# A change to a kernel

A Trainium2 kernel in raw Bass. Each change is traced through the code before it is run; then its result is given, and at the end why.

## The inputs

From the reference program:

~~~python
D_MODEL = 1024
BATCH = 1
SEQ = 256
DEPTH = 1
DEC_BATCH = 8
DEC_SEQ = 1
PAST_LEN = 256
PAGE_SIZE = 128
HEAD_DIM = 64
N_HEADS = D_MODEL // HEAD_DIM
ATTN_WIDTH = N_HEADS * HEAD_DIM
ROT_DIM = HEAD_DIM // 4
ROPE_THETA = 500000.0
MOBA_BLOCK = 256
MOBA_TOPK = 3
Q_CHUNK = 64
SSM_HEAD_DIM = 64
SSM_WIDTH = D_MODEL
SSM_HEADS = SSM_WIDTH // SSM_HEAD_DIM
SSM_GROUPS = 2
D_STATE = 128
CONV_W = 4
SSD_CHUNK = 128
CONV_DIM = SSM_WIDTH + 2 * SSM_GROUPS * D_STATE
MIX_WIDTH = ATTN_WIDTH + SSM_WIDTH
IN_COLS = 3 * ATTN_WIDTH + SSM_WIDTH + CONV_DIM + SSM_HEADS
PEER_HEADS = 8
PEER_NKEYS = 128
PEER_EXPERTS = PEER_NKEYS * PEER_NKEYS
PEER_QDIM = 256
PEER_TOPK = 16
PEER_CHUNK = 256
EPS = 1e-6
NEG_INF = -1e30
kernel_name = 'hybrid_moba_ssd_peer_step'
~~~

The reference program's inputs, by name, type and shape:

~~~text
x_prompt: float32 [1, 256, 1024]
x_sample: float32 [8, 1, 1024]
cache_k: float32 [1, 20, 128, 16, 64]
cache_v: float32 [1, 20, 128, 16, 64]
page_table: int32 [8, 2]
state_conv: float32 [1, 8, 3, 1536]
state_ssm: float32 [1, 8, 16, 64, 128]
g_mix: float32 [1, 1024]
w_in: float32 [1, 1024, 5648]
conv_w: float32 [1, 4, 1536]
conv_b: float32 [1, 1536]
dt_bias: float32 [1, 16]
a_log: float32 [1, 16]
d_skip: float32 [1, 16]
g_attn: float32 [1, 1024]
g_ssd: float32 [1, 1024]
w_out: float32 [1, 2048, 1024]
g_ffn: float32 [1, 1024]
peer_wq: float32 [1, 1024, 2048]
peer_keys: float32 [1, 8, 2, 128, 128]
peer_u: float32 [1, 16384, 1024]
peer_v: float32 [1, 16384, 1024]
g_final: float32 [1024]
~~~

## The kernel

This version passes the check below. Parts that the changes do not touch are left out, as marked.

~~~python
import math
from contextlib import ExitStack
import numpy as np
import concourse.bass as bass
from concourse import mybir
ALU = mybir.AluOpType
ACT = mybir.ActivationFunctionType
F32 = mybir.dt.float32
F32R = mybir.dt.float32r
BF16 = mybir.dt.bfloat16
U32 = mybir.dt.uint32
I32 = mybir.dt.int32
AX_X = mybir.AxisListType.X
P = 128
D = 1024
KD = D // P
TP = 256
NB = 8
NT = TP + NB
TT = TP // P
TILES = TT + 1
HD = 64
# ... lines 23 to 26 left out
ROT = HD // 4
# ... lines 28 to 36 left out
NKEY = 128
# ... lines 38 to 40 left out
SIDE, SPAN = 4, 32
NQ = NB // SIDE
N_IN, N_OUT, N_Q = PROJ, KD * MIXC // KD, 2 * PH
EPS = 1e-6
SCALE = HD ** -0.5
# ... lines 46 to 55 left out
GD = 16
# ... lines 57 to 61 left out
C_ID, C_ONE, C_IOTA, C_LAST, C_ROPS, C_AM, C_CM = np.cumsum([0, P, P, P, NT, NT, 3 * P]).tolist()
# ... lines 63 to 70 left out
def constants():
# ... lines 72 to 74 left out
    half = ROT // 2
# ... lines 76 to 97 left out
def build(nc, t):
    ctx = ExitStack()
    with ctx:
        def sb(name, shape, dt=F32, where=ctx):
            return where.enter_context(nc.sbuf_tensor(name, shape, dt))
        def ps(name, where, shape=(P, 512)):
            return where.enter_context(nc.psum_tensor(name, list(shape), F32))
        stage_sems = []
        def sem(name):
            stage_sems.append(nc.alloc_semaphore(name=name))
            return stage_sems[-1]
# ... lines 109 to 117 left out
        res = sb("res", [P, KD, NT])
        rffn = sb("rffn", [P, NT])
        ig = sb("ig", [P, 3, NT])
        ident = cst[:, C_ID:C_ID + P]
# ... lines 122 to 125 left out
        def chain(eng, name):
            s, n = sem(name), [0]
# ... lines 128 to 172 left out
        with ExitStack() as early:
            ssd = sb("ssd", [P, 2 * TT * GROUPS * P + 4 * TP + 8 * P], where=early)
            bcx = sb("bcx", [P, 2, TP], where=early)
            h0 = sb("h0", [P, P], where=early)
# ... lines 177 to 210 left out
        vtok = part(att, 2 * NT, TT, P)
        sc = part(att, 2 * NT + TP, 2, 3 * P)
        pt = part(att, 2 * NT + TP + 6 * P, 2, 3 * P)
        rr = part(att, 2 * NT + TP, 4, NT)
        cb, btok = part(ssd, 0, TT, GROUPS, P), part(ssd, 4 * P, TT, GROUPS, P)
        dec, wgt, xtok = part(ssd, 8 * P, 2, TP), part(ssd, 12 * P, 2, TP), part(ssd, 16 * P, TT, P)
        eb, cs, xw = part(ssd, 18 * P, 2, P), part(ssd, 20 * P, 2, P), part(ssd, 22 * P, TT, P)
# ... lines 218 to 228 left out
        hd = [ps(f"hd{i}", st) for i in range(2)]
        swb, bcp, xbp, yb = ps("swb", st), ps("bcp", st), ps("xbp", st), ps("yb", st)
# ... lines 231 to 234 left out
        def store(eng, dst, src, n=1):
            outs[0] += n
            return eng.dma_start(dst, src).then_inc(out_done, 16)
        x_in = [sem(f"x_in{n}") for n in range(4)]
        (cst_in, par_in, wdt_in, cmx_in, sel_in, old_in, ptab_in) = map(sem, (
            "cst_in", "par_in", "wdt_in", "cmx_in", "sel_in", "old_in", "ptab_in"))
        squared, summed, var1, root1, normed, pj_copied = map(sem, ("squared", "summed", "var1", "root1", "normed", "pj_copied"))
        dt_ready, dt_a, dt_b, dt_c, dt_d, dec_in, dd_exp, te_in, te_out, acs_ready, tok_ready, tok_copied = map(sem, (
            "dt_ready", "dt_a", "dt_b", "dt_c", "dt_d", "dec_in", "dd_exp", "te_in", "te_out", "acs_ready", "tok_ready",
            "tok_copied"))
        conv_done, silu_done, convs_done, silus_done, cb_ready, cb_copied, dd_done, dds_done, xdt_done, bc_ready, bc_copied, bc_kept, bc_in = map(
            sem, ("conv_done", "silu_done", "convs_done", "silus_done", "cb_ready", "cb_copied", "dd_done", "dds_done",
                  "xdt_done", "bc_ready", "bc_copied", "bc_kept", "bc_in"))
        hs_full = [sem(f"hs_full{s}") for s in range(HS)]
        hs_out = [sem(f"hs_out{s}") for s in range(HS)]
        decayed, fed, st_done, ys_done = map(sem, ("decayed", "fed", "st_done", "ys_done"))
        acs_kept, bcx_in, x_turned, x_copied, xw_ready, d_ready, eb_ready, e_ready, w_ready, hb_ready, h0_copied, h1_done, y_ready, y_done = map(
            sem, ("acs_kept", "bcx_in", "x_turned", "x_copied", "xw_ready", "d_ready", "eb_ready", "e_ready", "w_ready", "hb_ready",
                  "h0_copied", "h1_done", "y_ready", "y_done"))
        sw_free, qk_ready, s_ready, maxed, expd, p_ready, p_turned, pt_copied, o_ready, o_copied = map(sem, (
            "sw_free", "qk_ready", "s_ready", "maxed", "expd", "p_ready", "p_turned", "pt_copied", "o_ready",
            "o_copied"))
        page_full = [sem(f"page_full{s}") for s in range(NS)]
        (page_used, picked, zeroed, q_spread, own_ready, own_copied, max6, exp6, sel6_in, pt6_ready, pts_ready, cleared6, diffs6, rates6, fe_ready, spread6,
         v6_ready, v6_masked, att_s) = map(sem, (
             "page_used", "picked", "zeroed", "q_spread", "own_ready", "own_copied", "max6", "exp6", "sel6_in",
             "pt6_ready", "pts_ready", "cleared6", "diffs6", "rates6", "fe_ready", "spread6", "v6_ready", "v6_masked", "att_s"))
        pre_s, pre_p, pre_l = map(sem, ("pre_s", "pre_p", "pre_l"))
        sums_read, o_hi, o_lo, o_used, mix_hi, mix_lo = map(sem, (
            "sums_read", "out_hi", "out_lo", "out_used", "mix_hi", "mix_lo"))
        raw_o = ring[:].rearrange("p s k n -> p (s k n)").rearrange("p (r n) -> p r n", r=RAW)
        (z_done, gated, sq_s, sum_s, var_s, root_s, mixed_s, sq_p, sum_p, var_p, root_p, mixed_p, sq_l, sum_l, var_l, root_l,
         mixed_l, res_done) = map(sem, (
# ... lines 268 to 272 left out
        with nc.Block() as block:
            @block.sync
            def _(sp):
                for n in range(4):
                    sp.dma_start(res[:, 2 * n:2 * n + 2], t["x"][:, 2 * n:2 * n + 2]).then_inc(x_in[n], 16)
# ... lines 278 to 351 left out
                for j in range(SIDE):
                    sp.dma_start(sel6[j * SPAN:j * SPAN + NH], t["sel"]).then_inc(sel6_in, 16)
# ... lines 354 to 368 left out
            def _(pool):
                pool.wait_ge(dds_done, 1)
                pool.wait_ge(xdt_done, 1)
                for c in range(KD):
                    s, g = c % HS, c * GROUPS // KD
                    pool.wait_ge(hs_full[s], 16 * (c // HS) + 16)
                    for h in range(HALF, NB + HALF, HALF):
                        b = slice(h - HALF, h)
                        dec = nc.gpsimd.tensor_tensor(hs[:, s, b], hs[:, s, b], dds[:, c, 0, b].unsqueeze(2).broadcast_to([P, HALF, P]),
# ... lines 378 to 381 left out
                    for h in range(HALF, NB + HALF, HALF):
                        b = slice(h - HALF, h)
# ... lines 384 to 388 left out
                    for h in range(HALF, NB + HALF, HALF):
                        b = slice(h - HALF, h)
# ... lines 391 to 399 left out
            def _(pe):
                opened(pe, *ring_used)
                pe.wait_ge(cst_in, 16)
                for k in range(KD):
                    pe.wait_ge(squared, k // 2 + 1)
                    mm = nc.tensor.matmul(hd[0][:, 0:NT], ones, sq[:, k], start=(k == 0), stop=(k == KD - 1))
                mm.then_inc(summed, 1)
                pe.wait_ge(wdt_in, 16)
                for k in range(KD):
                    pe.wait_ge(normed, k + 1)
                    mm = nc.tensor.matmul(hd[1][0:NH, 0:NT], wdt[:, k], xn[:, k], start=(k == 0), stop=(k == KD - 1))
# ... lines 411 to 419 left out
                def scores(c):
# ... lines 421 to 426 left out
                    for j in range(2):
                        nc.tensor.transpose(hd[j][:, 3 * P:4 * P], proj[:, V0 + c, j * P:(j + 1) * P], ident)
                    for q0, q1, k1, at in ((0, P, P, 0), (P, TP, TP, P)):
                        for j in range(2):
                            r = slice(j * HD, (j + 1) * HD)
                            mm = nc.tensor.matmul(hd[j][:, at:at + k1], proj[r, Q0 + c, q0:q1], proj[r, K0 + c, 0:k1], start=True, stop=True)
                            if q0:
                                mm.then_inc(s_ready, 1)
                def turn_probs(c):
                    for j in range(2):
                        pe.wait_ge(p_ready, 2 * c + j + 1)
                        for n in range(3):
# ... lines 439 to 450 stand in the diff
                    else:
                        pe.wait_ge(h1_done, c)
                    pe.wait_ge(silu_done, 5 + c)
                    for k in range(TT):
                        mm = nc.tensor.transpose(xbp[:, k * P:(k + 1) * P], proj[:, X0 + c, k * P:(k + 1) * P], ident)
                    mm.then_inc(x_turned, 1)
                def ends(c):
                    g = c * GROUPS // KD
                    pe.wait_ge(xw_ready, c + 1)
                    for k in range(TT):
                        mm = nc.tensor.matmul(xbp[:, TP + k * P:TP + (k + 1) * P], btok[:, k, g], xw[:, k], start=True, stop=True)
# ... lines 462 to 477 stand in the diff
                    if i == 4:
                        pe.wait_ge(acs_ready, 1)
                        for k in range(TT):
                            for j, src in enumerate((acs, dth, dtw[:, 4])):
                                at = (k * 3 + j) * NH
                                mm = nc.tensor.transpose(yb[:, at:at + NH], src[:, k * P:(k + 1) * P], cst[0:NH, C_ID:C_ID + NH])
# ... lines 484 to 490 left out
                    if i == 6:
                        pe.wait_ge(silu_done, 4)
                        for k in range(TT):
                            for g in range(GROUPS):
                                tk = slice(k * P, (k + 1) * P)
                                at = (k * GROUPS + g) * P
                                nc.tensor.matmul(bcp[:, at:at + P], proj[:, B0 + g, tk], proj[:, C0 + g, tk], start=True, stop=True)
                                mm = nc.tensor.transpose(xbp[:, at:at + P], proj[:, B0 + g, tk], ident)
# ... lines 499 to 501 left out
                        for n, at in enumerate((B0, B0 + 1, C0, C0 + 1)):
                            mm = nc.tensor.transpose(hd[0][0:NB, n * P:(n + 1) * P], proj[:, at, TP:NT], ident)
# ... lines 504 to 517 left out
                def batch_in(n):
                    for j in range(SIDE):
                        page = n * SIDE + j
                        pe.wait_ge(page_full[page % NS], 16 * (page // NS) + 16)
                def key_batch(n):
                    q, g = n // NPG, n % NPG
                    batch_in(n)
                    for c in range(KD):
                        for j in range(SIDE):
                            mm = nc.tensor.matmul((swb, yb)[q][j * SPAN:j * SPAN + NH, g * P:(g + 1) * P],
                                                  q6[:, q * SIDE + j, c * NH:(c + 1) * NH],
                                                  pages[:, (n * SIDE + j) % NS, c * P:(c + 1) * P], start=(c == 0), stop=(c == KD - 1))
                    mm.then_inc(page_used, SIDE)
                def turn_sample_probs(q):
                    pe.wait_ge(exp6, q + 1)
                    for g in range(NPG):
                        mm = nc.tensor.transpose(hd[1][:, (q * NPG + g) * P:(q * NPG + g + 1) * P], p6[:, q, g * P:(g + 1) * P], ident)
                    mm.then_inc(pt6_ready, 1)
                def value_batch(n):
                    q, g = n // NPG, n % NPG
                    pe.wait_ge(pts_ready, q + 1)
                    batch_in(NQ * NPG + n)
# ... lines 540 to 544 left out
                    mm.then_inc(page_used, SIDE)
# ... lines 546 to 553 left out
                pe.wait_ge(cleared6, 1)
# ... lines 555 to 573 left out
                nc.tensor.matmul(hd[0][:, 0:TP], ones, sq_att[:, 0, 0:TP], start=True, stop=True).then_inc(sum_p, 1)
# ... lines 575 to 594 left out
                def spread_rates():
                    pe.wait_ge(fe_ready, 2 * NQ)
                    pe.wait_ge(sel6_in, 16 * SIDE)
# ... lines 598 to 601 left out
                def late_sums():
                    pe.wait_ge(var_p, 1)
                    pe.wait_ge(pre_l, 1)
                    nc.tensor.matmul(hd[0][:, 0:NB], ones, rr[:, 3, 0:NB], start=True, stop=True).then_inc(sum_l, 1)
# ... lines 606 to 626 left out
            def _(act):
# ... lines 628 to 632 left out
                for n in range(4):
                    act.wait_ge(x_in[n], 16)
                    nc.scalar.activation(sq[:, 2 * n:2 * n + 2], res[:, 2 * n:2 * n + 2], ACT.Square).then_inc(squared, 1)
                act.wait_ge(var1, 1)
                nc.scalar.activation(rstd[:, 0], rstd[:, 0], ACT.Sqrt).then_inc(root1, 1)
# ... lines 638 to 649 left out
                def exps(c):
                    for j in range(2):
                        act.wait_ge(maxed, 2 * c + j + 1)
                        nc.scalar.activation(sc[:, j, 0:P], sc[:, j, 0:P], ACT.Exp, bias=stat[:, j, 0:1], scale=SCALE,
                                             accum_out=stat[:, j, 2:3])
                        nc.scalar.activation(sc[:, j, P:3 * P], sc[:, j, P:3 * P], ACT.Exp, bias=stat[:, j, 1:2],
                                             scale=SCALE, accum_out=stat[:, j, 3:4]).then_inc(expd, 1)
# ... lines 657 to 664 left out
                def probs_out(c):
                    for j in range(2):
                        act.wait_ge(p_turned, 2 * c + j + 1)
                        nc.scalar.copy(pt[:, j], hd[j][:, 0:3 * P]).then_inc(pt_copied, 1)
                def attended(c):
                    for j in range(2):
                        r = slice(j * HD, (j + 1) * HD)
                        act.wait_ge(o_ready, 2 * c + j + 1)
                        nc.scalar.copy(mix[r, c, 0:TP], hd[j][r, 0:TP]).then_inc(o_copied, 1)
                copy(0)
                act.wait_ge(dt_a, 1)
                nc.scalar.activation(dtw[:, 2], dtw[:, 1], ACT.Exp, scale=-1.0).then_inc(dt_b, 1)
# ... lines 677 to 694 left out
                for i in range(6, CONV_CH):
                    copy(i)
                    silu(i - 1)
                    if i == 7:
                        act.wait_ge(bc_ready, 1)
                        nc.scalar.copy(brow.rearrange("b a n -> b (a n)"), hd[0][0:NB]).then_inc(bc_copied, 1)
                silu(CONV_CH - 1)
                silu_samples(1)
                for c in range(KD):
# ... lines 704 to 712 left out
                    nc.scalar.copy(h0[:], xbp[:, TP:TP + P]).then_inc(h0_copied, 1)
# ... lines 714 to 716 left out
                def sample_exps(b):
                    act.wait_ge(hs_out[0], 16 * (KD // HS))
                    act.wait_ge(max6, b + 1)
                    nc.scalar.activation(p6[:, b], (swb, yb)[b][:, 0:PAST], ACT.Exp, bias=s6[:, 1, b:b + 1], scale=SCALE,
                                         accum_out=s6[:, 2, b:b + 1]).then_inc(exp6, 1)
# ... lines 722 to 729 left out
                nc.scalar.activation(sq_att[:, :, 0:TP], mix[:, 0:KD, 0:TP], ACT.Square).then_inc(sq_p, 1)
# ... lines 731 to 733 left out
                nc.scalar.activation(sq_ssd[:], mix[:, KD:MIXC], ACT.Square).then_inc(sq_s, 1)
                act.wait_ge(diffs6, 2)
                nc.scalar.activation(s6[:, 4:6], s6[:, 4:6], ACT.Exp, scale=SCALE).then_inc(rates6, 1)
                act.wait_ge(var_s, 1)
                nc.scalar.activation(rr[:, 1:3], rr[:, 1:3], ACT.Sqrt).then_inc(root_s, 1)
                act.wait_ge(var_p, 1)
                nc.scalar.activation(rr[:, 0, 0:TP], rr[:, 0, 0:TP], ACT.Sqrt).then_inc(root_p, 1)
# ... lines 741 to 756 left out
                nc.scalar.activation(sq_att[:, :, TP:NT], mix[:, 0:KD, TP:NT], ACT.Square).then_inc(sq_l, 1)
                out_high(6, 11)
                act.wait_ge(var_l, 1)
                nc.scalar.activation(rr[:, 0, TP:NT], rr[:, 0, TP:NT], ACT.Sqrt).then_inc(root_l, 1)
# ... lines 761 to 765 left out
            def _(dve):
                own = sem("c_own")
# ... lines 768 to 777 left out
                for j in range(2):
                    nc.vector.memset(pick[j * HD:(j + 1) * HD].rearrange("p c h -> p (c h)")[:, j::NH + 2], 1.0).then_inc(picked, 1)
# ... lines 780 to 784 left out
                for k in range(KD):
                    nc.vector.scalar_tensor_tensor(out=xn[:, k], in0=res[:, k], scalar=par[:, P_GMIX + k:P_GMIX + k + 1],
# ... lines 787 to 815 left out
                link(nc.vector.tensor_scalar(x, hd[1][0:NH, 0:NT], par[0:NH, P_DTB:P_DTB + 1], None, ALU.add))
# ... lines 817 to 841 left out
                nc.vector.tensor_tensor(w[:, 0:TP], ab[:, 0:TP], dth[:, 0:TP], ALU.mult).then_inc(acs_ready, 1)
                conv(3)
                conv_samples(0)
                conv(4)
                dve.wait_ge(tok_ready, 1)
                nc.vector.tensor_copy(tokh[:].rearrange("p k j h -> p (k j h)"), yb[:, 0:TT * 3 * NH]).then_inc(tok_copied, 1)
                dve.wait_ge(dd_done, 1)
# ... lines 849 to 854 stand in the diff
                dve.wait_ge(cmx_in, 16)
                for k in range(TT):
                    at = k * GROUPS * P
                    nc.vector.tensor_tensor(cb[:, k], bcp[:, at:at + GROUPS * P].rearrange("p (g t) -> p g t", g=GROUPS),
                                            cmask.unsqueeze(1).broadcast_to([P, GROUPS, P]), ALU.mult).then_inc(cb_copied, 1)
                    nc.vector.tensor_copy(btok[:, k], xbp[:, at:at + GROUPS * P].rearrange("p (g t) -> p g t", g=GROUPS)
                                          ).then_inc(cb_copied, 1)
# ... lines 862 to 864 left out
                def ssd_in(c):
                    dve.wait_ge(x_turned, c + 1)
                    nc.vector.tensor_copy(xtok[:].rearrange("p k f -> p (k f)"), xbp[:, 0:TP]).then_inc(x_copied, 1)
                    dve.wait_ge(x_copied, c + 1)
                    for k in range(TT):
                        te = tokh[:, k, 2, 2 * c:2 * c + 2].unsqueeze(2).broadcast_to([P, 2, HD])
                        ins = nc.vector.tensor_tensor(xw[:, k].rearrange("p (j f) -> p j f", j=2),
                                                      xtok[:, k].rearrange("p (j f) -> p j f", j=2), te, ALU.mult)
# ... lines 873 to 879 left out
                def ssd_weights(c):
                    g = c * GROUPS // KD
                    for j in range(2):
                        dve.wait_ge(e_ready, 2 * c + j + 1)
                        for k in range(TT):
                            nc.vector.scalar_tensor_tensor(out=wgt[:, j, k * P:(k + 1) * P], in0=dec[:, j, k * P:(k + 1) * P],
# ... lines 886 to 888 left out
                        ins = nc.vector.tensor_tensor(cs[:, j], eb[:, j], proj[:, C0 + g, P:TP], ALU.mult)
                    ins.then_inc(w_ready, 1)
                def ssd_state(c):
                    dve.wait_ge(h0_copied, c + 1)
                    for j in range(2):
                        f = slice(j * HD, (j + 1) * HD)
                        ins = nc.vector.scalar_tensor_tensor(out=h1[:, c, f], in0=h0[:, f], scalar=eb[:, j, P - 1:P],
                                                             in1=xbp[:, TP + P + j * HD:TP + P + (j + 1) * HD],
                                                             op0=ALU.mult, op1=ALU.add)
                    ins.then_inc(h1_done, 1)
                def ssd_out(c):
                    dve.wait_ge(y_ready, c + 1)
                    for j in range(2):
                        r = slice(j * HD, (j + 1) * HD)
                        ins = nc.vector.scalar_tensor_tensor(out=mix[r, c + KD, 0:TP], in0=proj[r, c + X0, 0:TP],
                                                             scalar=par[r, P_DSK + c:P_DSK + c + 1], in1=yb[r, j * TP:(j + 1) * TP],
# ... lines 905 to 969 left out
                def sample_max(q):
                    dve.wait_ge(page_used, SIDE * NPG * (q + 1))
# ... lines 972 to 974 left out
                nc.vector.tensor_copy(s6[:, 3], pj[0][:, 0:NQ]).then_inc(own_copied, 1)
# ... lines 976 to 982 left out
                def probs_kept(q):
                    dve.wait_ge(pt6_ready, q + 1)
                    nc.vector.tensor_copy(pt6[:, q].rearrange("p g n -> p (g n)"), hd[1][:, q * PAST:(q + 1) * PAST]).then_inc(pts_ready, 1)
# ... lines 986 to 988 left out
                def sample_rates():
                    dve.wait_ge(exp6, NQ)
# ... lines 991 to 1015 left out
                dve.wait_ge(pt_copied, 2 * KD)
                dve.wait_ge(o_ready, 2 * KD)
                for n, bank in enumerate(pj):
                    nc.vector.tensor_scalar(rr[:, 1 + n], bank[:, 0:NT], GROUPS / D, EPS, ALU.mult, ALU.add).then_inc(sums_read, 1)
# ... lines 1020 to 1032 left out
                def mix_low(at, n, to, cols):
                    dve.wait_ge(mix_hi, at)
                    k = slice(4 * n, 4 * n + 4)
                    return nc.vector.tensor_tensor(to[:, :, cols], mix[:, k, cols], mixr[:, k, cols].bitcast(F32), ALU.subtract)
                lows = [mixr[:, MIXC:MIXC + 4], mixs, mixr[:, MIXC + 4:MIXC + 8], mixr[:, MIXC + 8:MIXC + 12]]
                sample_factors()
                for n in (2, 3):
                    mix_low(n - 1, n, lows[n], slice(0, NT)).then_inc(mix_lo, 1)
                def values_kept(q):
                    dve.wait_ge(page_used, N_PAGES - (NQ - 1 - q) * SIDE * NPG)
                    dve.wait_ge(hs_out[1 + q], 16 * (KD // HS))
                    for m, bank in enumerate(o6_bank[q]):
                        nc.vector.tensor_tensor(part(v6[:, q], m * 4 * P, NH // 2, HD), part(bank, 0, NH // 2, HD),
                                                head_of[:, m * NH // 2:(m + 1) * NH // 2].unsqueeze(2).broadcast_to([P, NH // 2, HD]),
                                                ALU.mult).then_inc(v6_masked, 1)
                values_kept(0)
                for n in (0, 1):
                    mix_low(n + 3, n, lows[n], slice(0, TP)).then_inc(mix_lo, 1)
# ... lines 1051 to 1053 left out
                link(nc.vector.tensor_copy(fe6, part(hd[1], KD * NB, KD, 2, NB)))
                dve.wait_ge(v6_ready, NQ)
                link(nc.vector.tensor_tensor(o6[:], proj[:, V0:V0 + KD, TP:NT], fe6[:, :, 1], ALU.mult),
                     nc.vector.tensor_tensor(tmp6, part(hd[1], 0, KD, NB), fe6[:, :, 0], ALU.mult))
# ... lines 1058 to 1061 left out
                link(nc.vector.tensor_scalar(rr[:, 0, TP:NT], hd[0][:, 0:NB], 1.0 / D, EPS, ALU.mult, ALU.add))
# ... lines 1063 to 1071 left out
                for n in (0, 1):
                    mix_low(5, n, lows[n], slice(TP, NT)).then_inc(mix_lo, 1)
                for d in range(KD):
                    i = 6 + d if d < 6 else 2 * d + 1
                    dve.wait_ge(o_used, 2 * i + 2)
                    nc.vector.tensor_tensor(res[:, d, :], res[:, d, :], out_bank[d][:, 0:NT], ALU.add).then_inc(res_done, 1)
# ... lines 1078 to 1082 left out
        LATE = NKEY - R0
        with ExitStack() as s8:
            split = sb("split", [P, 2, KD, NT], F32R, where=s8)
            acts = sb("acts", [P, NKEY, TP], where=s8)
            hl = sb("hl", [P, HL, 2, PIECE], F32R, where=s8)
            av = sb("av", [P, 2, TG, P], where=s8)
            bv = sb("bv", [P, 2, TG, BW], where=s8)
            bkey = sb("bkey", [P, BR, BW // BR + 2], where=s8)
            gtmp = sb("gtmp", [P, 2, TP], where=s8)
            warm = sb("warm", [P, 1], where=s8)
# ... lines 1093 to 1099 stand in the diff
            rows8 = part(head, 0, NB, D)
            xb, prod = part(head, NB * D, 2, D), part(head, (NB + 2) * D, D)
            gfin, y10 = part(head, (NB + 3) * D, D), part(head, (NB + 4) * D, TILES, D)
            sqd = part(head, (NB + 4 + TILES) * D, D)
            tail = acts[:, R0:NKEY].rearrange("p r n -> p (r n)")
            spot = [0]
            def view(*shape):
# ... lines 1107 to 1116 left out
            keys = view(2 * PH, NKEY)
            qst = view(RING, NT)
            scp = view(2 * PH, TT, NKEY)
            scs = view(2 * PH, NKEY)
            scs2 = view(2, NKEY)
            rest = view(TT, 2, NKEY)
# ... lines 1123 to 1137 left out
            bank = [ps(f"bank{i}", s8) for i in range(8)]
            qb, scb, tb = bank[4:8], bank[2:4], bank[4:6]
            s8b, stb = bank[0], bank[1]
            ub, rb, acc, smp = bank[0:2], bank[2:4], bank[4:8], bank[0:2]
            akey = bank[7][:, 0:P]
            sib = [part(bank[6], 0, 2, PH + 1, TOPK), part(bank[7], P, 2, PH + 1, TOPK)]
            scaled, sq8_done, sum8, var8, root8, sumt, srep_done, roott = map(sem, (
                "scaled", "sq8_done", "sum8", "var8", "root8", "sumt", "srep_done", "roott"))
            (keys_in, cleared, xn_done, x_split, sm_moved, found_done, exp8, sub8, g_done, back, turned8,
             ig_done, key_laid) = map(sem, (
                 "keys_in", "cleared", "xn_done", "x_split", "sm_moved", "found_done", "exp8", "sub8",
                 "g_done", "back", "turned8", "ig_done", "key_laid"))
            (xst_ready, xst_done, eidx_done, dot_done, gelu_s, wz_zero, wz_done, smp_done, gfin_in, acc_done, sq10, var10, root10,
             y_done, lo_dve, x_kept) = map(sem, (
                 "xst_ready", "xst_done", "eidx_done", "dot_done", "gelu_s", "wz_zero", "wz_done", "smp_done",
                 "gfin_in", "acc_done", "sq10", "var10", "root10", "y10_done", "lo_dve", "x_kept"))
            q_hi, q_lo, q_used, x_hi, pre8 = map(sem, ("q_hi", "q_lo", "q_used", "x_hi", "pre8"))
            q_copied = [sem(f"q_copied{i}") for i in range(RING)]
            sc_ready = [sem(f"sc_ready{i}") for i in range(2)]
            sc_copied = [sem(f"sc_copied{i}") for i in range(2)]
# ... lines 1158 to 1163 stand in the diff
            base, freed = (N_IN + N_OUT) // RING, N_IN // RING
            order = [("q", 0), ("q", 1), ("s", 0), ("q", 2), ("s", 1), ("q", 3), ("s", 2), ("s", 3)]
            with nc.Block() as block:
                @block.sync
                def _(sp):
                    sp.dma_start(keys, t["keys"]).then_inc(keys_in, 16)
# ... lines 1170 to 1194 left out
                    def v_piece(g, r):
                        return t["v_rows"][bass.ds(g * GRP + r // 2, 1)].rearrange("a p n -> p (a n)")[:, r % 2 * (D // 2):(r % 2 + 1) * (D // 2)]
# ... lines 1197 to 1211 left out
                    for b in range(NB):
# ... lines 1213 to 1216 left out
                        if b >= 2:
                            sp.wait_ge(dot_done, b - 1)
                        sp.dma_start(xb[:, b % 2], t["x_rows"][b:b + 1].broadcast_to([P, D])).then_inc(x_in8[b % 2], 16)
                        if b == 1:
                            v_stream(GS + 2, GD + 2)
                        if b >= 2:
# ... lines 1223 to 1233 stand in the diff
                    def low(piece, r):
                        pool.wait_ge(hi_done, piece + 1)
                        nc.gpsimd.tensor_tensor(hl[:, r % HL, 1], raw[:, r], hl[:, r % HL, 0].bitcast(F32),
                                                ALU.subtract).then_inc(lo_done, 1)
                    def v_lows(first, end):
                        with pool.Fori(first, end) as i:
                            for r in LO_P:
                                low(i * RAW + (N_U + r), r)
                    def gather(b, rows):
                        nc.gpsimd.indirect_dma_start(rows8[:, b], None, rows, bass.IndirectOffsetOnAxis(ap=eidx[:, b:b + 1], axis=0)
                                                     ).then_inc(rows_in[b], 16)
# ... lines 1245 to 1270 left out
                def _(pe):
# ... lines 1272 to 1275 left out
                    def turn_samples():
                        pe.wait_ge(xn_done, 2)
                        pe.wait_ge(roott, 2)
                        for k in range(KD):
                            nc.tensor.transpose(smp[k // 4][0:NB, k % 4 * P:(k % 4 + 1) * P], xs[:, k, TP:NT], ident
# ... lines 1281 to 1288 left out
                    def scaled_tile(t, s):
                        pe.wait_ge(x_split, 3)
                        for a in range(2):
                            n = 2 * (t - RING) + a
                            pe.wait_ge(q_hi, n + 1)
                            for kind, (m, x) in enumerate(((0, 0), (0, 1), (1, 0))):
# ... lines 1295 to 1329 left out
                    def up(turn, j, wait=True):
                        out = ub[j % 2][:, 0:TP]
                        if wait:
                            pe.wait_ge(gelu_done, turn * 4 + (j - 1))
                        for a in range(2):
                            r = 2 * j + a
                            pe.wait_ge(hi_done, turn * RAW + (r + 1))
                            for n, (m, x) in enumerate(((0, 0), (0, 1), (1, 0))):
# ... lines 1338 to 1352 left out
                    def down(g, p, last=False):
                        for s in range(GRP):
                            pe.wait_ge(wg_done, g * GRP + (s + 1))
                            for half in range(2):
                                r = 2 * s + half
# ... lines 1358 to 1360 left out
                                for a, m in ((0, 0), (1, 0), (0, 1)):
# ... lines 1362 to 1366 left out
                                    for k in range(TT):
                                        mm = nc.tensor.matmul(acc[2 * k + half][:], split[:, p, 2 * s + a, k * P:(k + 1) * P],
                                                              hl[:, r % HL, m], start=False, stop=False)
                                mm.then_inc(used, 1)
                    def last_chunk(p):
# ... lines 1372 to 1375 left out
                        for k in range(TT):
                            for half in range(2):
                                for a, m in ((0, 0), (1, 0), (0, 1)):
                                    mm = nc.tensor.matmul(acc[2 * k + half][:], split[:, p, 2 * s + a, k * P:(k + 1) * P],
                                                          hl[:, (2 * s + half) % HL, m], start=False, stop=(m == 1))
                                mm.then_inc(acc_done, 1)
                    def residual(out, rows, at):
                        for k in range(KD):
# ... lines 1384 to 1397 stand in the diff
                    for j in range(4):
                        up(0, j, wait=j > 1)
                    with pe.Fori(1, R0 // 4) as i:
                        for j in range(4):
                            up(i, j)
                    pe.wait_ge(found_done, 4)
                    pe.wait_ge(g_done, 2)
                    pe.wait_ge(back, 16 * PH)
                    for n in range(3):
                        if n == 2:
                            pe.wait_ge(ig_done, 1)
                        for k in range(TT):
                            nc.tensor.transpose(tb[n % 2][:, k * P:(k + 1) * P],
                                                found[:, n, k, 0:PH].rearrange("p h k -> p (h k)"), ident)
# ... lines 1412 to 1419 left out
                    for k in range(TT):
                        residual(acc[2 * k:2 * k + 2], P, k * P)
# ... lines 1422 to 1429 left out
                def _(act):
# ... lines 1431 to 1437 left out
                    for k in range(KD):
                        nc.scalar.activation(sq8[:, k], res[:, k], ACT.Square).then_inc(sq8_done, 1)
# ... lines 1440 to 1445 left out
                    for i in range(N_Q // RING):
                        for kind, s in order:
                            b = s % 2
                            if kind == "q":
# ... lines 1450 to 1461 left out
                                if i == 0 and s == 1:
# ... lines 1463 to 1465 left out
                                    nc.scalar.activation(rffn[:], rffn[:], ACT.Sqrt).then_inc(root8, 1)
                                if i == N_Q // RING - 1 and s == 2:
                                    for half in range(2):
                                        act.wait_ge(xst_ready, 4 * half + 4)
                                        nc.scalar.copy(xst[:, half * (D // 2):(half + 1) * (D // 2)], smp[half][0:NB]).then_inc(xst_done, 1)
# ... lines 1471 to 1474 left out
                            else:
# ... lines 1476 to 1479 left out
                                if i == 0 and s == 0:
                                    for half in range(2):
                                        k = slice(half * KD // 2, (half + 1) * KD // 2)
                                        act.wait_ge(xn_done, half + 1)
# ... lines 1484 to 1491 left out
                    def gelu(row):
# ... lines 1493 to 1502 left out
                        ins.then_inc(gelu_done, 1)
                    def keep(m):
                        act.wait_ge(g_out, m + 1)
                        nc.scalar.copy(acts[:, R0 + m + 1:NKEY, m * TG:(m + 1) * TG].rearrange("p c t -> p t c"),
                                       rb[m % 2][:].rearrange("p (t c) -> p t c", t=TG)[:, :, R0 + m + 1:NKEY]).then_inc(g_kept, 1)
                    for row in range(NKEY):
# ... lines 1509 to 1526 left out
                    for g in range(NG):
                        for n in range(RAW):
                            piece = N_U + HL + g * RAW + n
                            if piece < NPIECE:
                                high(piece)
                            if n < GRP and g < NG - 1:
                                weighted_high(g + 1, n)
# ... lines 1534 to 1544 stand in the diff
                    act.wait_ge(sq10, 2)
                    for n, (k, half) in enumerate(((0, 0), (0, 1), (1, 0), (1, 1))):
                        act.wait_ge(acc_done, n + 1)
                        nc.scalar.activation(prod[:, 0:D // 2], acc[2 * k + half][:], ACT.Square, accum_out=ss[:, k, half:half + 1]
                                             ).then_inc(sq10, 1)
                        act.wait_ge(sq10, n + 3)
                        if half:
                            act.wait_ge(var10, k + 2)
                            nc.scalar.activation(rs10[:, k:k + 1], rs10[:, k:k + 1], ACT.Sqrt).then_inc(root10, 1)
                @block.vector
                def _(dve):
                    for k in range(KD):
                        nc.vector.tensor_scalar(xn[:, k], res[:, k], par[:, P_GFFN + k:P_GFFN + k + 1], None, ALU.mult
# ... lines 1558 to 1574 left out
                    link(nc.vector.tensor_scalar(rffn[:], s8b[:, 0:NT], 1.0 / D, EPS, ALU.mult, ALU.add))
                    nc.vector.reciprocal(rffn[:], rffn[:]).then_inc(var8, 1)
                    def split_x():
# ... lines 1578 to 1581 left out
                        for half in range(2):
                            k = slice(half * KD // 2, (half + 1) * KD // 2)
                            nc.vector.tensor_tensor(xs[:, k], xn[:, k], rffn[:].unsqueeze(1).broadcast_to([P, KD // 2, NT]), ALU.mult
                                                    ).then_inc(xn_done, 1)
                        for half in range(2):
                            k = slice(half * KD // 2, (half + 1) * KD // 2)
                            dve.wait_ge(xn_done, half + 1)
                            dve.wait_ge(x_hi, half + 1)
# ... lines 1590 to 1643 left out
                    for n in range(3):
                        dve.wait_ge(turned8, n + 1)
                        nc.vector.tensor_copy(ig[:, n], tb[n % 2][:, 0:NT]).then_inc(ig_done, 1)
# ... lines 1647 to 1650 left out
                    nc.vector.memset(wz[:], 0.0).then_inc(wz_zero, 1)
                    def one_hots(m):
# ... lines 1653 to 1657 left out
                        for j in range(TG):
                            at = m * TG + j
                            hot = nc.vector.tensor_scalar(bv[:, m % 2, j], bkey[:, :, 0:BW // BR], ig[:, 0, at:at + 1],
                                                          ig[:, 2, at:at + 1], ALU.is_equal, ALU.mult)
                        hot.then_inc(g_b, 1)
                    def weigh(m):
                        dve.wait_ge(g_mm, m + 1)
                        dve.wait_ge(gelu_done, R0 + m + 1)
# ... lines 1666 to 1668 left out
                    def finish(row):
                        cut = TG * min(row - R0, NTG)
                        dve.wait_ge(gelu_done, row + 1)
# ... lines 1672 to 1692 left out
                    def dot(b):
                        dve.wait_ge(rows_in[b], 16)
                        dve.wait_ge(x_in8[b % 2], 16 * (b // 2) + 16)
                        link(nc.vector.tensor_tensor(prod, rows8[:, b], xb[:, b % 2], ALU.mult))
                        nc.vector.tensor_reduce(hdot[:, 0, b:b + 1], prod, AX_X, ALU.add).then_inc(dot_done, 1)
                        dve.wait_ge(dot_done, b + 1)
                    def norm(k, rows, n):
                        dve.wait_ge(sq10, n)
                        link(nc.vector.tensor_tensor(rs10[0:rows, k:k + 1], ss[0:rows, k, 0:1], ss[0:rows, k, 1:2], ALU.add))
                        link(nc.vector.tensor_scalar(rs10[0:rows, k:k + 1], rs10[0:rows, k:k + 1], 1.0 / D, EPS, ALU.mult, ALU.add))
                        nc.vector.reciprocal(rs10[0:rows, k:k + 1], rs10[0:rows, k:k + 1]).then_inc(var10, 1)
                    def scale(k, rows, n, out):
                        dve.wait_ge(gfin_in, 16)
                        dve.wait_ge(root10, n)
                        for half in range(2):
                            at = slice(half * (D // 2), (half + 1) * (D // 2))
                            nc.vector.scalar_tensor_tensor(out=y10[0:rows, k, at], in0=out[half][0:rows], scalar=rs10[0:rows, k:k + 1],
                                                           in1=gfin[0:rows, at], op0=ALU.mult, op1=ALU.mult).then_inc(y_done, 1)
# ... lines 1711 to 1713 left out
                    with dve.Fori(0, GD // 2) as i:
# ... lines 1715 to 1717 left out
                            low(i * 2 + p, 1)
                    for g in range(GD, NG):
                        low(g, 0)
                        if GD <= g < GD + NB:
                            dot(g - GD)
                        if g < NG - 1:
# ... lines 1724 to 1737 stand in the diff
                    scale(1, P, 3, acc[2:4])
def kernel(**inputs):
    import concourse.bacc as _bacc
    from concourse.bass_utils import run_bass_kernel_spmd as _run
    x = {k: np.asarray(v) for k, v in inputs.items()}
    n_pool = x["cache_k"].shape[1]
# ... lines 1744 to 1749 left out
    w_mix = tiles(w_in[:, :PROJ * P]).reshape(N_IN, P, D)[turn]
    turn = [2 * d + 1 for d in range(6)] + [2 * d for d in range(6)] + [13, 12, 15, 14]
    w_out = tiles(x["w_out"][0]).reshape(KD, P, 2, D).transpose(0, 2, 1, 3).reshape(N_OUT, P, D)[turn]
    cst, sel = constants()
    par = np.zeros((P, P_ALL), np.float32)
    for at, v in ((P_GMIX, col(x["g_mix"][0])), (P_CB, col(x["conv_b"][0])), (P_DSK, col(np.repeat(x["d_skip"][0], HD))),
# ... lines 1756 to 1760 left out
    ins = {
# ... lines 1762 to 1764 left out
        "w_ring": np.concatenate([w_mix, w_out, tiles(x["peer_wq"][0]).reshape(N_Q, P, D)]),
        "keys": x["peer_keys"][0].reshape(2 * PH, NKEY, P).transpose(2, 0, 1),
# ... lines 1767 to 1769 left out
        "cache_k": x["cache_k"][0].reshape(n_pool, PAGE, KD, P).transpose(0, 3, 2, 1).reshape(n_pool, P, D),
        "cache_v": x["cache_v"][0].reshape(n_pool, PAGE, D),
        "uv": x["peer_u"][0].reshape(NKEY, P, 2, KD // 2, P).transpose(0, 2, 4, 3, 1).reshape(-1, P, PIECE),
        "u_rows": x["peer_u"][0].reshape(NKEY * P, D),
        "v_rows": x["peer_v"][0].reshape(NKEY, P, D),
        "g_fin": np.broadcast_to(x["g_final"], (P, D)),
    }
    outs = {"y_out": (NT, D), "k_out": (P, KD, NT), "v_out": (P, KD, NT), "conv_p": (P, CONV_CH, CONV_W - 1),
# ... lines 1778 to 1787 left out
    t["x_rows"] = nc.dram_tensor("x_rows", (NB, D), F32, kind="Internal").ap()
# ... lines 1789 to 1793 left out
    tok = {n: np.asarray(r[f"out_{n}"]).transpose(2, 1, 0).reshape(NT, D) for n in ("k_out", "v_out")}
    tok["y_out"] = np.asarray(r["out_y_out"])
    heads = lambda a: (a[:TP].reshape(1, 1, TP, NH, HD), a[TP:].reshape(1, NB, 1, NH, HD))
# ... lines 1797 to 1805 left out
~~~

## The check

Each version is built for the chip and then run in the instruction-level simulator with its race detector on. The run must end, and the outputs must be finite and agree with the reference within bounds. A version can fail by a data race, a semaphore race, a deadlock, NaN or inf, wrong values, a read of memory that it has not written, or a refusal by the build. The simulator fills memory that was never written with NaN and refuses most reads of bytes that still belong to an earlier tile. The race detector takes semaphore waits and drains, with what follows from them, as order. Queue order serves between TensorE's matmuls and transposes, except in the row-tile case below; on another engine it does not order a compute instruction's write after an earlier compute instruction's read, whatever the distance. It also counts as data races, when nothing orders them, two engines on one PSUM bank and 32-partition quadrant, reads included; two matmuls from different row tiles of one tiling mode into one bank and quadrant; and two Pool instructions in which different Q7 cores both read or both write the same 16 partitions, the cores being counted from each operand's start partition. A wait on an engine's compute instruction covers its earlier compute instructions. Most reads of SBUF or PSUM bytes last written under another tensor's name are refused, padding included.

## Change 1, to the kernel above

~~~diff
--- before.py
+++ after.py
@@ -439,12 +439,15 @@
                             mm = nc.tensor.transpose(hd[j][:, n * P:(n + 1) * P], sc[:, j, n * P:(n + 1) * P], ident)
                         mm.then_inc(p_turned, 1)
                 def attend(c):
-                    for j in range(2):
-                        pe.wait_ge(pt_copied, 2 * c + j + 1)
-                        nc.tensor.matmul(hd[j][:, 0:P], vtok[:, 0], pt[:, j, 0:P], start=True, stop=True)
-                        nc.tensor.matmul(hd[j][:, P:TP], vtok[:, 0], pt[:, j, P:2 * P], start=True, stop=False)
-                        nc.tensor.matmul(hd[j][:, P:TP], vtok[:, 1], pt[:, j, 2 * P:3 * P], start=False, stop=True
-                                         ).then_inc(o_ready, 1)
+                    for n, (k, at) in enumerate(((0, 0), (0, P), (1, P))):
+                        for j in range(2):
+                            r = slice(j * HD, (j + 1) * HD)
+                            if n == 0:
+                                pe.wait_ge(pt_copied, 2 * c + j + 1)
+                            mm = nc.tensor.matmul(hd[j][r, at:at + P], vtok[:, k, r], pt[:, j, n * P:(n + 1) * P],
+                                                  start=(n < 2), stop=(n != 1))
+                            if n == 2:
+                                mm.then_inc(o_ready, 1)
                 def expand(c):
                     if c == 0:
                         pe.wait_ge(cb_copied, 2 * TT)
@@ -462,16 +465,16 @@
                     mm.then_inc(hb_ready, 1)
                 def mixed(c):
                     if c == 0:
-                        pe.wait_ge(tok_copied, 1)
+                        pe.wait_ge(cleared6, 2)
                     else:
                         pe.wait_ge(y_done, c)
                     pe.wait_ge(w_ready, c + 1)
                     pe.wait_ge(h0_copied, c + 1)
-                    for j in range(2):
-                        at = j * TP
-                        nc.tensor.matmul(yb[:, at:at + P], xtok[:, 0], wgt[:, j, 0:P], start=True, stop=True)
-                        nc.tensor.matmul(yb[:, at + P:at + TP], xtok[:, 1], wgt[:, j, P:TP], start=True, stop=False)
-                        mm = nc.tensor.matmul(yb[:, at + P:at + TP], h0[:], cs[:, j], start=False, stop=True)
+                    for n, k in enumerate((0, 1, 1)):
+                        for j in range(2):
+                            r, at = slice(j * HD, (j + 1) * HD), j * TP + k * P
+                            mm = nc.tensor.matmul(yb[r, at:at + P], h0[:, r] if n == 2 else xtok[:, k, r],
+                                                  cs[:, j] if n == 2 else wgt[:, j, k * P:(k + 1) * P], start=(n < 2), stop=(n != 1))
                     mm.then_inc(y_ready, 1)
                 for i in range(CONV_CH):
                     tile(i)
@@ -849,6 +852,8 @@
                 nc.vector.tensor_copy(dds[:].rearrange("p c a b -> p (c a b)"), swb[:, 0:KD * 2 * NB]).then_inc(dds_done, 1)
                 dve.wait_ge(dds_done, 1)
                 nc.vector.memset(swb[:], 0.0).then_inc(cleared6, 1)
+                dve.wait_ge(tok_copied, 1)
+                nc.vector.memset(yb[:], 0.0).then_inc(cleared6, 1)
                 conv(5)
                 conv(6)
                 dve.wait_ge(cb_ready, 1)
@@ -1093,7 +1098,7 @@
             xst = sb("xst", [NB, D], where=s8)
             eidx = sb("eidx", [P, NB], I32, where=s8)
             hdot = sb("hdot", [P, 2, NB], where=s8)
-            wz = sb("wz", [P, NB, NB], where=s8)
+            wz = sb("wz", [P, NB, NQ], where=s8)
             ss = sb("ss", [P, TILES, 2], where=s8)
             rs10 = sb("rs10", [P, TILES], where=s8)
             head = acts[:].rearrange("p r n -> p (r n)")
@@ -1158,6 +1163,7 @@
             raw_full = [sem(f"raw_full{i}") for i in range(RAW)]
             (hi_done, lo_done, used, gelu_done, g_b, g_mm, g_out, g_kept, row_done, wg_hi, wg_done) = map(sem, (
                 "hi_done", "lo_done", "piece_used", "gelu_done", "g_b", "g_mm", "g_out", "g_kept", "row_done", "wg_hi", "wg_done"))
+            smp_zero = sem("smp_zero")
             rows_in = [sem(f"rows_in{b}") for b in range(NB)]
             x_in8 = [sem(f"x_in8{b}") for b in range(2)]
             LO_P = [r for r in range(RAW) if r not in LO_V]
@@ -1223,11 +1229,15 @@
                             v_stream(GD + b, GD + b + 1)
                     v_stream(GD + NB, NG)
                     for n in range(2 * TT + 2):
-                        k, half = (TT, n) if n < 2 else ((n - 2) // 2, n % 2)
-                        rows = NB if k == TT else P
+                        half = n % 2
+                        cols = slice(half * (D // 2), (half + 1) * (D // 2))
                         sp.wait_ge(y_done, n + 1)
-                        store(sp, t["y_out"][k * P:k * P + rows, half * (D // 2):(half + 1) * (D // 2)],
-                              y10[0:rows, k, half * (D // 2):(half + 1) * (D // 2)])
+                        if n < 2:
+                            for j in range(SIDE):
+                                store(sp, t["y_out"][TP + j:NT:SIDE, cols], y10[j * SPAN:j * SPAN + NQ, TT, cols])
+                        else:
+                            k = (n - 2) // 2
+                            store(sp, t["y_out"][k * P:(k + 1) * P, cols], y10[:, k, cols])
                     sp.wait_ge(out_done, 16 * outs[0])
                 @block.gpsimd
                 def _(pool):
@@ -1384,14 +1394,20 @@
                             nc.tensor.matmul(out[k // 4][0:rows, k % 4 * P:(k % 4 + 1) * P], res[:, k, at:at + rows], ident,
                                              start=(k % 4 == 0), stop=False)
                     def samples():
-                        pe.wait_ge(gelu_done, NKEY)
-                        residual(smp, NB, TP)
-                        pe.wait_ge(wz_done, 1)
-                        for b in range(NB):
-                            pe.wait_ge(rows_in[b], 32)
+                        pe.wait_ge(smp_zero, 2)
+                        for k in range(KD):
+                            for j in range(SIDE):
+                                nc.tensor.matmul(smp[k // 4][j * SPAN:j * SPAN + NQ, k % 4 * P:(k % 4 + 1) * P], res[:, k, TP + j:NT:SIDE], ident,
+                                                 start=(k % 4 == 0), stop=False)
+                        pe.wait_ge(wz_done, 2)
+                        for q in range(NQ):
                             for half in range(2):
-                                mm = nc.tensor.matmul(smp[half][0:NB], wz[:, b], rows8[:, b, half * (D // 2):(half + 1) * (D // 2)],
-                                                      start=False, stop=(b == NB - 1))
+                                for j in range(SIDE):
+                                    b = q * SIDE + j
+                                    if half == 0:
+                                        pe.wait_ge(rows_in[b], 32)
+                                    mm = nc.tensor.matmul(smp[half][j * SPAN:j * SPAN + NQ], wz[:, b],
+                                                          rows8[:, b, half * (D // 2):(half + 1) * (D // 2)], start=False, stop=(q == NQ - 1))
                         mm.then_inc(smp_done, 1)
                     pe.wait_ge(roott, 2)
                     pe.wait_ge(xst_done, 2)
@@ -1534,11 +1550,11 @@
                         if g == GX + 1:
                             act.wait_ge(smp_done, 1)
                             for half in range(2):
-                                nc.scalar.activation(sqd[0:NB, half * (D // 2):(half + 1) * (D // 2)], smp[half][0:NB], ACT.Square,
-                                                     accum_out=ss[0:NB, TT, half:half + 1]).then_inc(sq10, 1)
+                                nc.scalar.activation(sqd[:, half * (D // 2):(half + 1) * (D // 2)], smp[half][:], ACT.Square,
+                                                     accum_out=ss[:, TT, half:half + 1]).then_inc(sq10, 1)
                         if g == GX + 2:
                             act.wait_ge(var10, 1)
-                            nc.scalar.activation(rs10[0:NB, TT:TT + 1], rs10[0:NB, TT:TT + 1], ACT.Sqrt).then_inc(root10, 1)
+                            nc.scalar.activation(rs10[:, TT:TT + 1], rs10[:, TT:TT + 1], ACT.Sqrt).then_inc(root10, 1)
                         if g == GD + NB:
                             act.wait_ge(dot_done, NB)
                             nc.scalar.activation(hdot[:, 1], hdot[:, 0], ACT.Gelu).then_inc(gelu_s, 1)
@@ -1724,14 +1740,20 @@
                             parts(g + 1, 1 - g % 2)
                         low(g, 1)
                         if g == GX + 1:
-                            norm(TT, NB, 2)
+                            norm(TT, P, 2)
                         if g == GX + 2:
-                            scale(TT, NB, 1, smp)
+                            scale(TT, P, 1, smp)
+                        if g == GD + NB:
+                            dve.wait_ge(gelu_done, NKEY)
+                            for bank_s in smp:
+                                nc.vector.memset(bank_s[:], 0.0).then_inc(smp_zero, 1)
                         if g == GD + NB + 1:
                             dve.wait_ge(gelu_s, 1)
                             dve.wait_ge(wz_zero, 1)
-                            nc.vector.tensor_tensor(wz[:].rearrange("p a b -> p (a b)")[:, ::NB + 1], hdot[:, 1], ig[:, 2, TP:NT], ALU.mult
-                                                    ).then_inc(wz_done, 1)
+                            for q in range(NQ):
+                                b = slice(q * SIDE, (q + 1) * SIDE)
+                                nc.vector.tensor_tensor(wz[:, b, q], hdot[:, 1, b], ig[:, 2, TP + q * SIDE:TP + (q + 1) * SIDE], ALU.mult
+                                                        ).then_inc(wz_done, 1)
                     norm(0, P, 4)
                     scale(0, P, 2, acc[0:2])
                     norm(1, P, 6)
~~~

### Trace

1. Hunks in order.
- `attend`: loops swapped; outputs narrowed to `hd[j][r, at:at+P]`, stationary `vtok[:, k, r]`; sems `pt_copied`, `o_ready`.
- `mixed`: first wait `tok_copied 1` becomes `cleared6 2`; outputs narrowed to `yb[r, ...]`.
- DVE: wait `tok_copied`, memset of `yb`, second `cleared6` increment.
- `wz` becomes [P, 8, 2]; new `smp_zero`.
- SP: sample rows of `y_out` stored by four strided DMAs per half.
- `samples`: `gelu_done` wait replaced by `smp_zero 2`; sample q*4+j lands at `smp` partition j*32+q.
- ACT Square and Sqrt, DVE `norm` and `scale` widened to 128 partitions.
- DVE memsets of `smp` at g == GD+NB = 24; `wz` written in two parts.

2. `attend` flags. n=0: k=0, columns 0:128, start True, stop True. n=1: k=0, columns 128:256, start True, stop False. n=2: k=1, columns 128:256, start False, stop True, moving `pt[:, j, 256:384]`. Each j has its own bank, so n=2 adds onto n=1. `o_ready` gains 2 per c, j=0 first: c=0 gives 1, 2; c=7 gives 15, 16, as `attended` expects with `2*c+j+1`. `attended` reads only `hd[j][r, 0:TP]`, all written. All matmuls have K=128 from partition 0, so there is a single row tile.

3. Does `vtok` get read earlier than before? The first read is still the j=0, n=0 matmul behind `pt_copied >= 2c+1`. The j=1 writes to `hd[1]` follow `pt_copied >= 2c+2`, which also covers ACT's read of `hd[1][:, 0:384]`. At `o_ready` = 2c+1 ACT reads `hd[0]` while PE writes `hd[1]`, a different bank. The last reads of `vtok` and `pt` sit in the matmul that gives 2c+2, as before.

4. `mixed` flags within one bank. j=0 writes partitions 0:64 at columns 0 and 128; j=1 writes partitions 64:128 at 256 and 384. Order: n0j0, n0j1, n1j0 (start), n1j1 (start), n2j0, n2j1. Does n1j1's start clear j=0's bits? The Trainium skill, "PSUM — Partial Sum Buffer", states that the clear covers the bank only on the quadrants the matmul writes; j=1 writes quadrants 2-3, so n2j0 still accumulates. `ssd_out` reads `yb[r, j*TP:(j+1)*TP]`, exactly the written block.

5. The `yb` memset. It follows `dve.wait_ge(tok_copied, 1)`, which orders it after DVE's read of `yb`; that read followed `tok_ready`, the PE transposes. `mixed(0)` waits `cleared6 >= 2`, met only by both memsets. The older `pe.wait_ge(cleared6, 1)` comes later in PE's program, after PE has waited for 2. Both increments come from one engine's FIFO queue, so value 1 means the `swb` memset. The memset exists because `sample_exps` reads `yb[:, 0:PAST]` on all partitions while `key_batch` writes 16 of each 32 and `mixed` no longer fills partitions 64:128 of columns 0:256; it supplies zeros there. The neighbour `conv(5)` has its body left out.

6. Who else touches `smp`? `smp = bank[0:2]`, the same banks as `ub`, `s8b`, `stb`. `up` writes `ub[j%2]`, `gelu` reads it and increments `gelu_done`. The memsets follow `dve.wait_ge(gelu_done, NKEY)`, the wait PE formerly held, so they follow every gelu read and, through it, the `up` writes. ACT's `xst` copy from `smp` is earlier on ACT than the last gelu and is covered by that wait. The two memsets write different banks. PE waits `smp_zero >= 2`.

7. Deadlock? The memsets sit at DVE g=24. `samples` already waited on `wz_done`, produced at g=25, later in the same DVE stream. At g=25 DVE was not shown waiting for `gelu_done` 128, but ACT's row loop with all gelus precedes its g loop, where `gelu_s` is produced at g=24. At DVE g=24, `low(24,0)` depends on ACT's `high` pieces of the g loop, so the gelus are behind ACT by then or need nothing from later DVE work that g=25's `gelu_s` wait did not already need. Only `parts` and `low(g,1)` of g=25 lie between the two points, and these serve later ACT work. No cycle forms.

8. Residual in `samples`. k=0: four matmuls with start True, quadrants j=0..3, partitions 32j:32j+2, columns 0:128 of `smp[0]`; each clears only its own quadrant. k=1..3 overwrite on clear bits and set them; k=4 repeats this in `smp[1]`. `res[:, k, TP+j:NT:4]` is columns 256+j and 260+j, so row q at quadrant j is sample 4q+j. Output starts 0, 32, 64, 96 match those in the passing `key_batch` and are the column positions that "TensorE: Matmul & The Clock Gate" in the Trainium skill allows. The step-4 stationary operand is an element step within the partition.

9. Expert sums. b = 4q+j; `wz[:, b]` is [128, 2], nonzero only in column q; the output is quadrant j, rows 0:2, adding onto the residual with bits set. Row q receives sample b's weighted rows; the other row receives zero. `rows_in[b] >= 32` is waited at half 0, before either read. `smp_done` rides the last matmul.

10. `wz` writes. `wz[:, 0:4, 0]` and `wz[:, 4:8, 1]` are disjoint, both after `wz_zero` and `gelu_s`; `hdot[:, 1, b]` and `ig[:, 2, 256+4q:260+4q]` match in shape. PE waits `wz_done >= 2`.

11. Widened norm. ACT reads `smp[half][:]` after `smp_done`; unused partitions hold the memset zero, ordered through `smp_zero` and PE. Their sum is 0, giving 1/EPS = 1e6, root 1e3, finite; `y10` there is 0. `sqd`, `ss`, `rs10`, `y10` columns for TT are the same byte ranges on more partitions; `sqd` and `y10` lie in `acts`, whose earlier users span all partitions and were ordered against the 8-row write by the same waits. `gfin[0:128]` is read whole by `scale(0, P, ...)` and loaded behind `gfin_in`. DVE's `scale` reads `smp` after `root10`, which follows `var10` and `sq10 >= 2`, hence after ACT's reads.

12. Stores. n=0,1 wait `y_done` 1, 2; `y_out[256+j:264:4]` is rows 256+j and 260+j from partitions 32j, 32j+1, matching step 8. n=2..5 give k=0,0,1,1 and half=0,1,0,1, as before. `store` counts each call in `outs[0]`, so the final wait grows by 6 × 16. Rows are disjoint and 2 KiB contiguous.

13. Weighing. No printed line shows a fault. One extra semaphore is small against the 256 on the core, of which some are reserved, though the total and the freeing between stages are left out. Left-out users of `hd[j]` or `yb` partitions no longer written by `attend` or `mixed` cannot be checked. The riskiest new access is the memset of `smp` over banks shared with `ub`, closed by `dve.wait_ge(gelu_done, NKEY)` and `pe.wait_ge(smp_zero, 2)`. The version is expected to pass.

Verdict before the run: it passes the check (chance of passing: 77 in 100).

### Result

The version passed the check. It also gave the right result on a Trainium2 chip.

## Why change 1 passed

A near version read memory that it had not written, or went out of bounds:

~~~text
RuntimeError: Attempt to read data for psum tensor yb (id: 8) accessed memory that's partially uninitialized
~~~

From that version to this one:

~~~diff
--- before.py
+++ after.py
@@ -466,5 +466,5 @@
                 def mixed(c):
                     if c == 0:
-                        pe.wait_ge(tok_copied, 1)
+                        pe.wait_ge(cleared6, 2)
                     else:
                         pe.wait_ge(y_done, c)
@@ -853,4 +853,6 @@
                 dve.wait_ge(dds_done, 1)
                 nc.vector.memset(swb[:], 0.0).then_inc(cleared6, 1)
+                dve.wait_ge(tok_copied, 1)
+                nc.vector.memset(yb[:], 0.0).then_inc(cleared6, 1)
                 conv(5)
                 conv(6)
@@ -1162,4 +1164,5 @@
             (hi_done, lo_done, used, gelu_done, g_b, g_mm, g_out, g_kept, row_done, wg_hi, wg_done) = map(sem, (
                 "hi_done", "lo_done", "piece_used", "gelu_done", "g_b", "g_mm", "g_out", "g_kept", "row_done", "wg_hi", "wg_done"))
+            smp_zero = sem("smp_zero")
             rows_in = [sem(f"rows_in{b}") for b in range(NB)]
             x_in8 = [sem(f"x_in8{b}") for b in range(2)]
@@ -1392,5 +1395,5 @@
                                              start=(k % 4 == 0), stop=False)
                     def samples():
-                        pe.wait_ge(gelu_done, NKEY)
+                        pe.wait_ge(smp_zero, 2)
                         for k in range(KD):
                             for j in range(SIDE):
@@ -1741,4 +1744,8 @@
                         if g == GX + 2:
                             scale(TT, P, 1, smp)
+                        if g == GD + NB:
+                            dve.wait_ge(gelu_done, NKEY)
+                            for bank_s in smp:
+                                nc.vector.memset(bank_s[:], 0.0).then_inc(smp_zero, 1)
                         if g == GD + NB + 1:
                             dve.wait_ge(gelu_s, 1)
~~~

The weak place is `yb`. The new `mixed` writes only `yb[r, at:at + P]`: j=0 fills partitions 0:64 of columns 0:256, and j=1 fills partitions 64:128 of columns 256:512. `sample_exps` later reads `(swb, yb)[b][:, 0:PAST]` on all 128 partitions, while `key_batch` writes only `j * SPAN:j * SPAN + NH`, 16 of each 32. So partitions 80:96 and 112:128 of columns 0:256 get nothing from either writer; the early transposes into `yb` reach only columns 0:96. The original kernel was protected because its matmuls wrote `yb[:, at:at + P]` on every partition.

The rule comes from the message: a read of partly unwritten PSUM is refused. The near version lacks `nc.vector.memset(yb[:], 0.0)` and stopped on "psum tensor yb ... partially uninitialized". The message names no reader.

Two waits make the memset safe. `dve.wait_ge(tok_copied, 1)` puts it after DVE's copy out of `yb`. `pe.wait_ge(cleared6, 2)` puts the first `mixed` matmul after it, and replaces the old `tok_copied` wait, which it implies.

The shared bank in `mixed` also holds: the Trainium skill, "PSUM — Partial Sum Buffer", says a start clears bits only on the quadrants written, so j=1 leaves j=0's open sum intact.

The trace in hindsight. Step 5 decided it: it tied the memset to `sample_exps` reading `yb[:, 0:PAST]` on all partitions and checked both waits; the near version, without that memset, stopped on an uninitialized read of `yb`. One sentence of step 7 is false: besides `parts` and `low(g, 1)`, `low(g, 0)` of g=25 also lies between the `smp` memsets and the `wz` writes, since it opens each pass of the loop. Step 7 rested on left-out bodies (`low`, `parts`, the gelu rows); step 11 assumed the earlier users of `sqd` and `y10` in `acts` and their waits; step 5 placed `pe.wait_ge(cleared6, 1)` after `mixed(0)` without the call site printed. The pass settles the doubts of step 13 on semaphore count and left-out readers of `hd[j]` and `yb`, and the question of step 7 on deadlock. Step 13 named the `smp` memset as riskiest; the near run stopped on `yb`, so omitting only the `smp` memset is not run.

To carry over. When matmul outputs into a PSUM tensor are narrowed to fewer partitions, list every later reader of that tensor, in later phases too, and check that each partition and column it reads still has a writer. A memset of the whole bank that fills the gap must be ordered after the bank's last reader and before the next matmul into that bank, here by two waits.
